# HGRN2 key transposition: turned keys moved from SBUF to SBUF by strips on the Sync and GpSimd DMA queues, with their semaphore counts

A Trainium2 kernel in raw Bass, reviewed for correctness before it was run.

## The reference

~~~python
import math
import jax, jax.numpy as jnp
from jax import lax
import numpy as np
D_MODEL = 1024
BATCH = 1
SEQ = 512
DEPTH = 2
N_MIXERS = 2
EXPAND = 2
D_INNER = EXPAND * D_MODEL
EPS = 1e-6
HG_DK = 128
HG_HEADS = D_INNER // HG_DK
HG_DV = D_INNER // HG_HEADS
HG_CHUNK = 32
ATT_HEAD_DIM = 128
ATT_HEADS = D_INNER // ATT_HEAD_DIM
DILATED_GROUPS = ((128, 1), (512, 4), (2048, 16))
N_GROUPS = len(DILATED_GROUPS)
ATT_BLOCK = 128
N_BUCKETS = 32
MAX_DISTANCE = 2048
N_A = (DEPTH + 1) // 2
N_B = DEPTH // 2
ATT_IN_COLS = (3 * N_GROUPS + 1) * D_INNER
HG_IN_COLS = 4 * D_INNER
kernel_name = "hgrn2_dilated_swa_interleaved_hybrid"
def rmsnorm(x, g):
    xf = x.astype(jnp.float32)
    y = xf * lax.rsqrt(jnp.mean(xf * xf, axis=-1, keepdims=True) + EPS)
    return (y * g.astype(jnp.float32)).astype(x.dtype)
def proj_cols(u, w, start, width):
    return u @ w[:, start:start + width]
def hgrn2_mixer(u, w_in, lb, norm_g, w_out):
    B, S, _ = u.shape
    W = D_INNER
    q = proj_cols(u, w_in, 0, W)
    f_pre = proj_cols(u, w_in, W, W)
    i_in = proj_cols(u, w_in, 2 * W, W)
    gate = proj_cols(u, w_in, 3 * W, W)
    f = lb + (1.0 - lb) * jax.nn.sigmoid(f_pre.astype(jnp.float32))
    log_f = jnp.log(f)
    k = 1.0 - f
    n_chunks = S // HG_CHUNK
    def chunks(t):
        t = t.astype(jnp.float32).reshape(B, n_chunks, HG_CHUNK, HG_HEADS, -1)
        return t.transpose(1, 0, 3, 2, 4)
    causal = jnp.tril(jnp.ones((HG_CHUNK, HG_CHUNK), dtype=bool))
    def step(state, xs):
        q_c, k_c, lf_c, v_c = xs
        b = jnp.cumsum(lf_c, axis=2)
        b_last = b[:, :, -1:, :]
        q_dec = q_c * jnp.exp(b)
        scores = jnp.einsum('bhcd,bhsd->bhcs', q_dec, k_c * jnp.exp(-b))
        scores = jnp.where(causal, scores, 0.0)
        o = (jnp.einsum('bhcs,bhse->bhce', scores, v_c)
             + jnp.einsum('bhcd,bhde->bhce', q_dec, state))
        state = (jnp.exp(b_last[:, :, 0, :])[..., None] * state
                 + jnp.einsum('bhcd,bhce->bhde', k_c * jnp.exp(b_last - b), v_c))
        return state, o
    s0 = jnp.zeros((B, HG_HEADS, HG_DK, HG_DV), jnp.float32)
    _, o = lax.scan(step, s0, (chunks(q), chunks(k), chunks(log_f), chunks(i_in)))
    o = o.transpose(1, 0, 3, 2, 4).reshape(B, S, HG_HEADS, HG_DV)
    o = o * lax.rsqrt(jnp.mean(o * o, axis=-1, keepdims=True) + EPS)
    o = o.reshape(B, S, D_INNER) * norm_g.astype(jnp.float32)
    y = o * jax.nn.silu(gate.astype(jnp.float32))
    return y.astype(u.dtype) @ w_out
def t5_bucket(dist):
    max_exact = N_BUCKETS // 2
    df = jnp.maximum(dist, 1).astype(jnp.float32)
    large = max_exact + (jnp.log(df / max_exact) / math.log(MAX_DISTANCE / max_exact)
                         * (N_BUCKETS - max_exact)).astype(jnp.int32)
    large = jnp.minimum(large, N_BUCKETS - 1)
    return jnp.where(dist < max_exact, dist, large)
def dilated_group(q, k, v, bias_table, window, dilation):
    B, S, H, E = q.shape
    d = dilation
    L = S // d
    n_blk = -(-L // ATT_BLOCK)
    Lp = n_blk * ATT_BLOCK
    sub_window = window // d
    def by_residue(t):
        t = t.reshape(B, L, d, H, E).transpose(0, 2, 1, 3, 4)
        return jnp.pad(t, ((0, 0), (0, 0), (0, Lp - L), (0, 0), (0, 0)))
    def banded(t):
        t = jnp.pad(t, ((0, 0), (0, 0), (ATT_BLOCK, 0), (0, 0), (0, 0)))
        t = t.reshape(B, d, n_blk + 1, ATT_BLOCK, H, E)
        return jnp.concatenate([t[:, :, :-1], t[:, :, 1:]], axis=3)
    qb = by_residue(q).reshape(B, d, n_blk, ATT_BLOCK, H, E)
    kb = banded(by_residue(k))
    vb = banded(by_residue(v))
    a = jnp.arange(ATT_BLOCK)[:, None]
    c = jnp.arange(2 * ATT_BLOCK)[None, :]
    rel = ATT_BLOCK + a - c
    band = (rel >= 0) & (rel <= sub_window)
    kpos = (jnp.arange(n_blk)[:, None, None] - 1) * ATT_BLOCK + c[None]
    mask = band[None] & (kpos >= 0)
    bucket = t5_bucket(jnp.maximum(rel, 0) * d)
    bias = bias_table[bucket].astype(jnp.float32).transpose(2, 0, 1)
    s = jnp.einsum('brnqhe,brnkhe->brnhqk', qb, kb,
                   preferred_element_type=jnp.float32) * (E ** -0.5) + bias
    s = jnp.where(mask[None, None, :, None], s, -1e30)
    m = jnp.max(s, axis=-1, keepdims=True)
    p = jnp.exp(s - m)
    den = jnp.sum(p, axis=-1)
    o = jnp.einsum('brnhqk,brnkhe->brnqhe', p, vb.astype(jnp.float32))
    o = o / den.transpose(0, 1, 2, 4, 3)[..., None]
    lse = (m[..., 0] + jnp.log(den)).transpose(0, 1, 2, 4, 3)
    o = o.reshape(B, d, Lp, H, E)[:, :, :L].transpose(0, 2, 1, 3, 4).reshape(B, S, H, E)
    lse = lse.reshape(B, d, Lp, H)[:, :, :L].transpose(0, 2, 1, 3).reshape(B, S, H)
    return o, lse
def dilated_attention_mixer(u, w_in, rel_bias, w_out):
    B, S, _ = u.shape
    W = D_INNER
    outs, lses = [], []
    for g, (window, dilation) in enumerate(DILATED_GROUPS):
        base = 3 * g * W
        q = proj_cols(u, w_in, base, W).reshape(B, S, ATT_HEADS, ATT_HEAD_DIM)
        k = proj_cols(u, w_in, base + W, W).reshape(B, S, ATT_HEADS, ATT_HEAD_DIM)
        v = proj_cols(u, w_in, base + 2 * W, W).reshape(B, S, ATT_HEADS, ATT_HEAD_DIM)
        table = rel_bias[:, g * ATT_HEADS:(g + 1) * ATT_HEADS]
        o, lse = dilated_group(q, k, v, table, window, dilation)
        outs.append(o)
        lses.append(lse)
    wts = jax.nn.softmax(jnp.stack(lses, axis=0), axis=0)
    o = jnp.einsum('gbsh,gbshe->bshe', wts, jnp.stack(outs, axis=0)).reshape(B, S, W)
    gate = proj_cols(u, w_in, 3 * N_GROUPS * W, W)
    y = o * jax.nn.silu(gate.astype(jnp.float32))
    return y.astype(u.dtype) @ w_out
def setup_inputs(seed: int = 0) -> dict:
    key = jax.random.key(seed)
    ks = jax.random.split(key, 10)
    f32 = jnp.float32
    x = jax.random.normal(ks[0], (BATCH, SEQ, D_MODEL), f32)
    ln_g = 1.0 + 0.02 * jax.random.normal(ks[1], (DEPTH, D_MODEL), f32)
    hg_w_in = jax.random.normal(ks[2], (N_A, D_MODEL, HG_IN_COLS), f32) * D_MODEL ** -0.5
    hg_lb_logits = 0.1 * jax.random.normal(ks[3], (DEPTH + 1, D_INNER), f32)
    hg_norm_g = 1.0 + 0.02 * jax.random.normal(ks[4], (N_A, D_INNER), f32)
    hg_w_out = jax.random.normal(ks[5], (N_A, D_INNER, D_MODEL), f32) * D_INNER ** -0.5
    att_w_in = jax.random.normal(ks[6], (N_B, D_MODEL, ATT_IN_COLS), f32) * D_MODEL ** -0.5
    att_w_out = jax.random.normal(ks[7], (N_B, D_INNER, D_MODEL), f32) * D_INNER ** -0.5
    rel_bias = 0.2 * jax.random.normal(ks[8], (N_BUCKETS, N_GROUPS * ATT_HEADS), f32)
    final_g = 1.0 + 0.02 * jax.random.normal(ks[9], (D_MODEL,), f32)
    return {"x": x, "ln_g": ln_g, "hg_w_in": hg_w_in, "hg_lb_logits": hg_lb_logits,
            "hg_norm_g": hg_norm_g, "hg_w_out": hg_w_out, "att_w_in": att_w_in,
            "att_w_out": att_w_out, "rel_bias": rel_bias, "final_g": final_g}
def reference(x, ln_g, hg_w_in, hg_lb_logits, hg_norm_g, hg_w_out, att_w_in, att_w_out,
              rel_bias, final_g):
    lower_bounds = jnp.cumsum(jax.nn.softmax(hg_lb_logits.astype(jnp.float32), axis=0), axis=0)
    h = x
    for i in range(DEPTH):
        u = rmsnorm(h, ln_g[i])
        j = i // N_MIXERS
        if i % N_MIXERS == 0:
            y = hgrn2_mixer(u, hg_w_in[j], lower_bounds[i], hg_norm_g[j], hg_w_out[j])
        else:
            y = dilated_attention_mixer(u, att_w_in[j], rel_bias, att_w_out[j])
        h = h + y.astype(h.dtype)
    return rmsnorm(h, final_g)
_drawn_inputs = setup_inputs
def setup_inputs(seed=0):
    import zlib
    import numpy as np
    out = dict(_drawn_inputs(seed))
    spreads = {}
    factors = {}
    for name, (base, spread) in spreads.items():
        noise = np.random.default_rng([zlib.crc32(name.encode()), seed]).standard_normal(out[name].shape)
        drawn = base * np.exp(spread * noise) if base else spread * noise
        out[name] = __import__('jax').numpy.asarray(drawn.astype(out[name].dtype))
    for name, factor in factors.items():
        out[name] = (out[name] * factor).astype(out[name].dtype)
    return out
~~~

## The kernel before

This version passed the check below.

Parts that the change does not touch are left out, as marked.

~~~python
import itertools
from contextlib import ExitStack
import numpy as np
import concourse.bass as bass
from concourse import mybir
F32 = mybir.dt.float32
F32R = mybir.dt.float32r
ALU = mybir.AluOpType
ACT = mybir.ActivationFunctionType
AX = mybir.AxisListType
ds = bass.ds
P = 128
S = 512
D = 1024
W = 2048
KT = D // P
H = W // P
HQ = 4
NQ = H // HQ
ST = S // P
CH = 32
NC = P // CH
GROUPS = 3
RES = 4
BUCKETS = 32
EPS = 1e-6
QSCALE = float(P) ** -0.5
MASKED = -1e30
LN_MAX = 2.0 ** 63
SLOTS = 4
TW = 1024
BANKS = 3
EXT = 384
class Layer:
    def __init__(self, tile0, event0, value0, per_head, groups):
        self.value0 = value0
        self.per_head, self.groups = per_head, groups
        self.tile0, self.event0 = tile0, event0
        self.pro = 4 * groups
        self.heads = HQ * per_head
        self.T = self.heads + self.pro + 4
        self.EV = self.heads + self.pro + 8
        assert self.T % SLOTS == 0 and self.EV % BANKS == 0 and tile0 % SLOTS == 0
        self.tiles = self.pro + (NQ - 1) * self.T + self.heads + 4
        self.events = self.pro + (NQ - 1) * self.EV + self.heads + 16
    def tile(self, q, n):
        first = self.tile0 + n + (0 if q is None else self.pro)
        off = 0 if q is None else q * self.T
        turn = 0 if q is None else q * (self.T // SLOTS)
        return off + first, first % SLOTS, turn + first // SLOTS
    def event(self, q, n):
        first = self.event0 + n + (0 if q is None else self.pro)
        off = 0 if q is None else q * self.EV
        turn = 0 if q is None else q * (self.EV // BANKS)
        return off + first, first % BANKS, turn + first // BANKS
    def kind(self, n, last):
        if n < self.heads:
            return "head", n // self.per_head, n % self.per_head
        n -= self.heads
        if not last:
# ... lines 61 to 66 left out
HG = Layer(0, 0, 0, 3, 1)
AT = Layer(HG.tiles, HG.events, 3 * NQ * HG.groups, 7, GROUPS)
HG_COLS = (1 * W, 0 * W, 3 * W)
AT_COLS = (0, W, 3 * W, 4 * W, 6 * W, 7 * W, 9 * W)
HG_VALUE = (2 * W,)
AT_VALUE = (2 * W, 5 * W, 8 * W)
IN_LOOP = (2, 0, 1)
F_, Q_, G_ = 0, 1, 2
Q0, K0, Q1, K1, Q2, K2, GA = range(7)
LINKS_HG = 4 * 5
LINKS_AT = 4 * 8
CLASSES = 4
MEM = P // CLASSES
PAIR = P + MEM
STEPS = P // (CLASSES * RES)
TILES = [(0, 0)] + [(b, c) for b in range(1, ST) for c in (b - 1, b)] + [(r, g) for g in (1, 2) for r in range(RES)]
NATURAL = 2 * ST - 1
TURNED = NATURAL + RES
BATCHES = [range(i, min(i + 4, TURNED)) for i in range(0, TURNED, 4)]
def program(nc, x, ln_g, hg_w_in, hg_lb, hg_norm, hg_w_out, at_w_in, at_w_out, rel_bias, final_g,
            consts, classes, relmask, out):
    ctx = ExitStack()
    with ctx:
        def sb(name, shape, dt=F32):
            return ctx.enter_context(nc.sbuf_tensor(name, shape, dt))
        def sem(name):
            return ctx.enter_context(nc.semaphore(name))
        x_v = x.rearrange("(t p) d -> t p d", p=P)
        out_v = out.rearrange("(t p) d -> t p d", p=P)
        w_in = {HG: hg_w_in.rearrange("(k p) n -> p k n", p=P), AT: at_w_in.rearrange("(k p) n -> p k n", p=P)}
        w_out = {HG: hg_w_out.rearrange("(k p) n -> p k n", p=P), AT: at_w_out.rearrange("(k p) n -> p k n", p=P)}
        ext_dram = nc.dram_tensor("ext_rows", [GROUPS, H, EXT], F32, kind="Internal").ap()
        bias_dram = nc.dram_tensor("bias_tiles", [H, P, 4 * P], F32, kind="Internal").ap()
        keys_dram = nc.dram_tensor("turned_keys", [P, NC, (ST - 1) * CH], F32, kind="Internal").ap()
        nat_dram = nc.dram_tensor("natural_stats", [2, S], F32, kind="Internal").ap()
        res_dram = nc.dram_tensor("residue_stats", [2, S], F32, kind="Internal").ap()
        param = sb("param", [P, 80])
        lb = sb("lb", [P, H])
        ident = sb("ident", [P, P])
        causal = sb("causal", [P, 2, P])
        restart = sb("restart", [P, S])
        ones = sb("ones", [P, P])
        ones_r = sb("ones_r", [P, P], F32R)
        u = {"hi": sb("u_hi", [P, KT, S], F32R), "lo": sb("u_lo", [P, KT, S], F32R)}
        hT = sb("hT", [P, KT, S])
        raw = sb("raw", [P, SLOTS, TW])
        w = {"hi": sb("w_hi", [P, SLOTS, TW], F32R), "lo": sb("w_lo", [P, SLOTS, TW], F32R)}
        y = {"hi": sb("y_hi", [P, HQ, S], F32R), "lo": sb("y_lo", [P, HQ, S], F32R)}
        v_sb = [sb(f"v{g}", [P, ST, S]) for g in range(GROUPS)]
        y_f = sb("y_f", [P, S])
        eg = sb("eg", [P, S])
        sg = sb("sg", [P, S])
        tmp = sb("tmp", [P, 2, S])
        osq_hi, osq_lo = sb("osq_hi", [P, S], F32R), sb("osq_lo", [P, S], F32R)
        osq = {"hi": osq_hi[:, :], "lo": osq_lo[:, :]}
        rstd = sb("rstd", [P, S])
        rows = sb("rows", [P, 10, S])
        ef, fg, kk, lnf, bb, eb, enb, kend, turned_row, sT = [rows[:, i, :] for i in range(10)]
        turned_keys = turned_row[:, 0:(ST - 1) * P].rearrange("p (q n b) -> p q n b", q=NC, n=CH)
        sq_sum = rows[:, 0, :]
        qx = sb("qx", [P, ST, NC + 1, NC, CH])
        aft = sb("aft", [P, S])
        kT = sb("kT", [P, P, ST - 1])
        keys_of = lambda b: kT[:, :, b]
        state = sb("state", [P, ST - 1, P])
        qk = sb("qk", [P, 6, S])
# ... lines 133 to 161 left out
        def q_steps(b, r, j, n):
            at = ((b * (NC + 1) + r) * NC + j) * CH
            return bass.AP(qx_flat.tensor, qx_flat.offset + at, [list(qx_flat.ap[0]), [(NC + 1) * CH, n], [1, CH]])
        relb_sb = bias_n[0:H, 0:GROUPS * BUCKETS]
        fg_bc = v_sb[0][:, 0:2, :].rearrange("p a b -> p (a b)")
        proj = [ctx.enter_context(nc.psum_tensor(f"proj{i}", [P, S], F32)) for i in range(BANKS)]
        inner = [ctx.enter_context(nc.psum_tensor(f"inner{i}", [P, S], F32)) for i in range(5)]
# ... lines 169 to 172 left out
        const_loaded = [sem(f"const_loaded{i}") for i in range(8)]
        loaded = [sem(f"loaded{i}") for i in range(SLOTS)]
        bank_free = [sem(f"bank_free{i}") for i in range(BANKS)]
        def sems(names):
            return [sem(n) for n in names.split()]
        ones_ready, ones_r_ready, eps_ready, x_T, x_copied = sems("ones_ready ones_r_ready eps_ready x_T x_copied")
        x_squared, x_rstd_step, x_rstd, diag_ready, rstd_spread = sems("x_squared x_rstd_step x_rstd diag_ready rstd_spread")
        param_T, param_ready, lb_step, lb_exp = sems("param_T param_ready lb_step lb_exp")
        gain_T, gain_ready, half_hi_ready, half_w_ready = sems("gain_T gain_ready half_hi_ready half_w_ready")
        ext_ready, ext_stored, bias_stored = sems("ext_ready ext_stored bias_stored")
        sp_met, pool_met = sems("sp_met pool_met")
        hi_ready, w_ready, value_tile_done, proj_done = sems("hi_ready w_ready value_tile_done proj_done")
        raw_hi_ready, raw_ready = sems("raw_hi_ready raw_ready")
        sq_ready, sq_added, feature_sums = sems("sq_ready sq_added feature_sums")
        rcol_step, rcol_ready, rstd_step = sems("rcol_step rcol_ready rstd_step")
        rstd_ready, u_made, u_hi_ready, u_ready = sems("rstd_ready u_made u_hi_ready u_ready")
        link_hg, link_at = sems("link_hg link_at")
        sigf_bounded, sigf_step, sigf_ready = sems("sigf_bounded sigf_step sigf_ready")
        sigma_bounded, sigma_step, sigma_ready = sems("sigma_bounded sigma_step sigma_ready")
        f_ready, lnf_ready, b_ready, eb_ready = sems("f_ready lnf_ready b_ready eb_ready")
        q_ready, keys_ready, scores_done, sT_ready = sems("q_ready keys_ready scores_done sT_ready")
        kend_ready = sem("kend_ready")
        keys_turned, keys_stored, keys_loaded = sems("keys_turned keys_stored keys_loaded")
        kT_done, kT_ready, U_done, state_ready = sems("kT_done kT_ready U_done state_ready")
        squared, osq_hi_ready, osq_ready = sems("squared osq_hi_ready osq_ready")
        osum_done, orstd_step, orstd_ready = sems("osum_done orstd_step orstd_ready")
        O_done, y_made, y_hi_ready, y_ready = sems("O_done y_made y_hi_ready y_ready")
        nat_done, res_done, nat_logits = sems("nat_done res_done nat_logits")
        res_logits, nat_probs, res_probs, bias_used = sems("res_logits nat_probs res_probs bias_used")
        stat_a, stat_b, merge_in, merge_exp = sems("stat_a stat_b merge_in merge_exp")
        scaled, T_done, T_even, T_odd = sems("scaled T_done T_even T_odd")
        spread_out = sem("spread_out")
        blocks_turned, pT_moved = sems("blocks_turned pT_moved")
        r_moved = [sem(f"r_moved{s}") for s in range(ST)]
        v_moved = [sem(f"v_moved{s}") for s in range(ST)]
        v_turned = [sem(f"v_turned{i}") for i in range(2)]
        fin_T, fin_base, fin_sq, fin_step, fin_rstd, fin_ready = sems("fin_T fin_base fin_sq fin_step fin_rstd fin_ready")
        fin_gained, fin_scaled = sems("fin_gained fin_scaled")
        bias_loaded = [sem("bias_n_loaded"), sem("bias_r_loaded")]
        out_stored = [sem(f"out_stored{i}") for i in range(2 * ST)]
        def head(q, h):
            return q * HQ + h
        OWN_KEYS = 2
        def by_transfer(last, h):
            return not (last and h >= HQ - OWN_KEYS)
        def square_of(transfer):
            return tmp[:, 0, :] if transfer else enb[:, :]
        def own_keys(g):
            return g - (H - OWN_KEYS) + 1
        def quads(eng, body):
            with eng.Fori(0, NQ - 1) as q:
                body(q, False)
            body(NQ - 1, True)
        def wait_turn(eng, met, signal, value):
            eng.wait_ge(signal, value)
            eng.sem_inc(met, 1)
        def wait_emptied(eng, layer, q, e):
            _, bank, before = layer.event(q, e)
            eng.wait_ge(bank_free[bank], before + 1)
        def wait_tile_done(eng, layer, q, n, last):
            if q is None:
                kind, group, part = "value", n // 4, n % 4
                count, e = layer.value0 + 3 * group + part + 1, 4 * group + 3
            else:
                kind, group, part = layer.kind(n, last)
                count = layer.value0 + 3 * layer.groups * (q + 1) + 3 * group + part + 1
                e = {"head": n, "value": layer.heads + 4 * group + 3,
                     "out": layer.heads + (8 if last else layer.pro) + 2 * part + 1}[kind]
            if kind == "value" and part < 3:
                eng.wait_ge(value_tile_done, count)
            else:
                eng.wait_ge(proj_done, layer.event(q, e)[0] + 1)
        def value_bank(layer, q, e):
            first = 0 if q is None else layer.heads
# ... lines 247 to 263 left out
        def _(sp):
            def tile_source(layer, q, kind, group, part, in_loop):
                if kind == "head":
                    cols = (HG_COLS if layer is HG else AT_COLS)[part]
                    return w_in[layer][:, :, ds(head(q, group) * P + cols, P)], KT
                if kind == "value":
                    col = HG_VALUE[0] if layer is HG else AT_VALUE[IN_LOOP[group] if in_loop else group]
                    return w_in[layer][:, 2 * part:2 * part + 2, ds(q * (HQ * P) + col, HQ * P)], 2
                return w_out[layer][:, ds(q * HQ, HQ), part * 2 * P:(part + 1) * 2 * P], HQ
            def load(slot, source, k):
                sp.dma_start(raw[:, slot, :].rearrange("p (k n) -> p k n", k=k), source).then_inc(loaded[slot], 16)
            def load_after(layer, q, n, last):
                number, slot, _ = layer.tile(q, n)
                ahead = n + SLOTS
                if q is None:
                    where = (None, "value", ahead // 4, ahead % 4) if ahead < layer.pro else \
                        (0, *layer.kind(ahead - layer.pro, False))
                elif ahead < layer.quad_tiles(last):
                    what = layer.kind(ahead, last)
                    where = (q + 1 if what[0] == "value" else q, *what)
                elif not last:
                    where = (q + 1, *layer.kind(ahead - layer.T, False))
                elif layer is HG:
                    where, layer = (None, "value", 0, ahead - layer.quad_tiles(last)), AT
                else:
                    return
                wait_turn(sp, sp_met, w_ready, number + 1)
                load(slot, *tile_source(layer, 0 if where[0] is None else where[0], *where[1:], where[0] is not None))
            def load_x(t):
                sp.dma_start(nat[t].rearrange("p a b -> p (a b)"), x_v[t]).then_inc(x_loaded[t], 16)
            load_x(0)
            sp.dma_start(ident[:, :], consts[:, 0:P]).then_inc(const_loaded[0], 16)
            sp.dma_start(prow[0:16, P:2 * P], ln_g.rearrange("r (h p) -> (r h) p", p=P)).then_inc(const_loaded[3], 16)
            for t in range(1, ST):
                load_x(t)
            for n in range(1, SLOTS):
                load(n, *tile_source(HG, 0, "value", 0, n, False))
            sp.dma_start(prow[0:48, 0:P], hg_lb.rearrange("r (h p) -> (r h) p", p=P)).then_inc(const_loaded[1], 16)
            sp.dma_start(prow[48:64, 0:P], hg_norm.rearrange("r (h p) -> (r h) p", p=P)).then_inc(const_loaded[2], 16)
            sp.dma_start(causal[:, :, :].rearrange("p a b -> p (a b)"), consts[:, P:3 * P]).then_inc(const_loaded[4], 16)
            sp.dma_start(restart[:, :], consts[:, 3 * P:3 * P + S]).then_inc(const_loaded[4], 16)
            sp.dma_start(ext_sb, relmask).then_inc(const_loaded[6], 16)
            sp.dma_start(same_class[:, :], classes).then_inc(const_loaded[7], 16)
            with nc.allow_non_contiguous_dma("bias table with the heads on partitions"):
                sp.dma_start(relb_sb, rel_bias.rearrange("b (g h) -> h (b g)", g=GROUPS)).then_inc(const_loaded[5], 16)
            for layer in (HG, AT):
                for n in range(layer.pro):
                    load_after(layer, None, n, False)
                def body(q, last):
                    for n in range(layer.quad_tiles(last)):
                        load_after(layer, q, n, last)
                quads(sp, body)
            sp.wait_ge(O_done, 2 * H)
            sp.dma_start(fg_bc, final_g.rearrange("(a d) -> a d", a=1).broadcast_to([P, D])).then_inc(const_loaded[0], 16)
            own = [i for i in range(2 * ST) if i != 2 * ST - 2]
            for n, i in enumerate(own):
                sp.wait_ge(fin_ready, n + 1)
                sp.dma_start(out_v[i // 2, :, (i % 2) * S:(i % 2 + 1) * S], nat[i // 2][:, i % 2, :])\
                    .then_inc(out_stored[i], 16)
            for s in out_stored:
                sp.wait_ge(s, 16)
            sp.wait_ge(ext_stored, 16)
        @block.gpsimd
        def _(pool):
            nc.gpsimd.memset(ones[:, :], 1.0).then_inc(ones_ready, 1)
            def load_bias(g):
                pool.dma_start(bias_n[:, :], bias_dram[ds(g, 1), :, 0:2 * P].rearrange("a p n -> p (a n)"))\
                    .then_inc(bias_loaded[0], 16)
                pool.dma_start(bias_r[:, :], bias_dram[ds(g, 1), :, 2 * P:2 * P + PAIR].rearrange("a p n -> p (a n)"))\
                    .then_inc(bias_loaded[1], 16)
            pool.wait_ge(const_loaded[5], 16)
            pool.wait_ge(const_loaded[6], 16)
            def turn_chunks(q):
                for s in (1, 3):
                    _, bank, filled = HG.event(q, s + (0 if q is None else HG.heads))
                    wait_turn(pool, pool_met, bank_free[bank], filled + 1)
                    for c in range(NC):
                        pool.dma_start(v_sb[0][c * CH:(c + 1) * CH, s, :],
                                       staged_hg[(NC - 1 - c) * CH:(NC - c) * CH, s // 2, :]).then_inc(v_turned[s // 2], 16)
            runs = list(bias_runs())
            for n, (g, bucket, first, count) in enumerate(runs):
                if n == len(runs) // 2:
                    turn_chunks(None)
                run = slice(g * EXT + first, g * EXT + first + count)
                ins = nc.gpsimd.tensor_scalar(ext_sb[:, run], ext_sb[:, run],
                                              relb_sb[:, bucket * GROUPS + g:bucket * GROUPS + g + 1], None, ALU.add)
            ins.then_inc(ext_ready, 1)
            def move_keys(q, h):
                wait_turn(pool, pool_met, keys_turned, head(q, h) + 1)
                pool.dma_start(keys_dram, turned_keys.rearrange("p q n b -> p q (n b)")).then_inc(keys_stored, 16)
                wait_turn(pool, pool_met, keys_stored, 16 * (head(q, h) + 1))
                for c in range(NC):
                    pool.dma_start(kT[c * CH:(c + 1) * CH, :, :].rearrange("t (i n) b -> t i (n b)", i=NC),
                                   keys_dram[:, c, :].rearrange("(i t) n -> t i n", t=CH)).then_inc(keys_loaded, 16)
            def hg_body(q, last):
                for h in range(HQ):
                    if by_transfer(last, h):
                        move_keys(q, h)
                if not last:
                    turn_chunks(q)
            quads(pool, hg_body)
            pool.wait_ge(ext_ready, 1)
            pool.dma_start(ext_dram.rearrange("g h e -> h g e"),
                           ext_sb.rearrange("h (g e) -> h g e", g=GROUPS)).then_inc(ext_stored, 16)
            pool.wait_ge(ext_stored, 16)
            pool.dma_start(bias_dram[:, :, 0:2 * P], bass.AP(ext_dram.tensor, P - 1, [[EXT, H], [-1, P], [1, 2 * P]]))\
                .then_inc(bias_stored, 16)
            for c in range(CLASSES):
                own = slice(c * MEM, (c + 1) * MEM)
                pool.dma_start(bias_dram[:, own, 2 * P:3 * P],
                               bass.AP(ext_dram.tensor, H * EXT + 2 * P - 1 - c, [[EXT, H], [-CLASSES, MEM], [1, P]]))\
                    .then_inc(bias_stored, 16)
                pool.dma_start(bias_dram[:, own, 3 * P:3 * P + MEM],
                               bass.AP(ext_dram.tensor, 2 * H * EXT + 2 * P - 1, [[EXT, H], [-1, MEM], [1, MEM]]))\
                    .then_inc(bias_stored, 16)
            pool.wait_ge(bias_stored, 16 * (1 + 2 * CLASSES))
            load_bias(0)
            def move_classes(q, steps):
                for s in steps:
                    _, bank, filled = AT.event(q, (2 * ST if q is None else AT.heads) + s)
                    wait_turn(pool, pool_met, bank_free[bank], filled + 1)
                    for c in range(CLASSES):
                        for r in range(RES):
                            own = c * MEM + s * STEPS
                            pool.dma_start(v_sb[2][own:own + STEPS, r, :],
                                           staged(q, 2, s)[c * RES + r::CLASSES * RES, :]).then_inc(v_moved[s], 16)
            def move_residues(q):
                for s in range(ST):
                    _, bank, filled = AT.event(q, ST + s if q is None else AT.heads + 2 * ST + s)
                    wait_turn(pool, pool_met, bank_free[bank], filled + 1)
                    for r in range(RES):
                        pool.dma_start(v_sb[1][s * MEM:(s + 1) * MEM, r, :], staged(q, 1, s)[r::RES, :])\
                            .then_inc(r_moved[s], 16)
            move_residues(None)
            move_classes(None, range(ST))
            def move_blocks(q, h):
                wait_turn(pool, pool_met, blocks_turned, q * HQ + h + 1)
                for i in range(NC):
                    for j in range(NC):
                        pool.dma_start(pT_far[j * CH:(j + 1) * CH, i, :, :], turned[i * CH:(i + 1) * CH, j, :, :])\
                            .then_inc(pT_moved, 16)
            def body(q, last):
                for h in range(HQ):
                    g = head(q, h)
                    if h:
                        move_blocks(q, h - 1)
                    if not (last and h == HQ - 1):
                        wait_turn(pool, pool_met, bias_used, 2 * g + 2)
                        load_bias(g + 1)
                if not last:
                    move_blocks(q, HQ - 1)
                    wait_turn(pool, pool_met, O_done, H + head(q, HQ - 1) + 1)
                    move_classes(q, range(2))
                    move_residues(q)
                    move_classes(q, range(2, ST))
            quads(pool, body)
        @block.tensor
        def _(pe):
# ... lines 422 to 427 left out
            def head_tile(layer, q, n, half, first=False):
                number, slot, _ = layer.tile(q, n)
# ... lines 430 to 440 left out
            def values(layer, q, group, s, half):
# ... lines 442 to 446 left out
                for i in range(2 * half, 2 * half + 2):
                    number, slot, _ = layer.tile(q, first + i)
# ... lines 449 to 460 left out
            def value_step(layer, group, k, s):
                number, slot, _ = layer.tile(None, 4 * group + k // 2)
# ... lines 463 to 487 left out
            def out_column(layer, q, tile, event, c, heads):
                number, slot, _ = layer.tile(q, tile)
# ... lines 490 to 492 left out
                for k in heads:
                    if c == 0:
                        pe.wait_ge(y_ready, (0 if layer is HG else H) + head(q, k) + 1)
                    at = (2 * k + c % 2) * P
                    ins = split_matmuls(proj[bank], lambda a: w[a][:, slot, at:at + P],
# ... lines 498 to 507 left out
            def last_head_rows(t, half):
                h = HQ - 1
                first = AT.heads + 2 * half
                slot = AT.tile(NQ - 1, first)[1]
                if t == 0:
                    pe.wait_ge(w_ready, AT.tile(NQ - 1, first + 1)[0] + 1)
# ... lines 514 to 598 left out
            def scores(g, transfer):
                pe.wait_ge(keys_ready, g + 1)
                for b in range(ST):
                    for c in range(NC):
                        own = strip(b, c)
                        to = p_sc[own, b * P + c * CH:(b + 1) * P].rearrange("p (j c) -> p j c", c=CH)
                        ins = nc.tensor.matmul(to, aft[:, b * P + c * CH:b * P + (c + 1) * CH],
                                               q_steps(b, 0, c, NC - c), start=True, stop=True)
                ins.then_inc(scores_done, 1)
                if transfer:
                    return
                pe.wait_ge(kend_ready, g + 1)
                for c in range(NC):
                    nc.tensor.matmul(p_kT[strip(1, c), P:2 * P], kend[:, P + c * CH:P + (c + 1) * CH], ident[:, :],
                                     start=True, stop=True)
                for b in range(0, ST - 1, 2):
                    ins = nc.tensor.transpose(p_kT[:, b * P:(b + 1) * P], kend[:, b * P:(b + 1) * P], ident[:, :])
                ins.then_inc(kT_done, 1)
            def updates(g, h, transfer):
                if h == 0:
                    for turned in v_turned:
                        pe.wait_ge(turned, (g // HQ + 1) * 16 * NC)
                if transfer:
                    pe.wait_ge(keys_loaded, 16 * NC * (g + 1))
                else:
                    pe.wait_ge(kT_ready, own_keys(g))
                for b in range(ST - 1):
                    ins = nc.tensor.matmul(p_U[:, b * P:(b + 1) * P], keys_of(b), v_sb[0][:, b, h * P:(h + 1) * P],
                                           start=True, stop=True)
                ins.then_inc(U_done, 1)
            def outputs(g, h):
                pe.wait_ge(q_ready, g + 1)
                pe.wait_ge(sT_ready, g + 1)
                pe.wait_ge(state_ready, g + 1)
                for b in range(ST):
                    s = slice(b * P, (b + 1) * P)
                    ins = nc.tensor.matmul(p_O[:, s], v_sb[0][:, b, h * P:(h + 1) * P], sT[:, s],
                                           start=True, stop=(b == 0))
                    if b:
                        ins = nc.tensor.matmul(p_O[:, s].rearrange("p (j c) -> p j c", c=CH), state[:, b - 1, :],
                                               q_steps(b, 1, 0, NC), start=False, stop=True)
                ins.then_inc(O_done, 1)
            def norm_sum(g):
                pe.wait_ge(osq_ready, g + 1)
                nc.tensor.matmul(p_ss[:, :], ones_r[:, :], osq["hi"], start=True, stop=False)
# ... lines 644 to 654 left out
            def hg_body(q, last):
                for h in range(HQ):
                    for half in range(2 * HG.per_head):
                        head_tile(HG, q, HG.per_head * h + half // 2, half % 2, first=(h == 0 and half < 2))
                        if h:
                            recurrence(head(q, h - 1), h - 1, half, by_transfer(last, h - 1))
                for half in range(KT):
                    if last:
                        out_column(HG, q, HG.heads + half // 2, HG.heads + half, half, range(HQ - 1))
                    else:
                        values(HG, q, 0, half // 2, half % 2)
                    recurrence(head(q, HQ - 1), HQ - 1, half, by_transfer(last, HQ - 1))
                out_projection(HG, q, last)
            quads(pe, hg_body)
# ... lines 669 to 757 left out
            def at_body(q, last):
                for h in range(HQ):
                    for half in range(2 * AT.per_head):
                        head_tile(AT, q, AT.per_head * h + half // 2, half % 2)
                        if h:
                            attention(head(q, h - 1), q, h - 1, half - 1, last)
                        if half == 2 * K1:
                            natural_logits(q, h)
                        elif half == 2 * GA and h == 0:
                            residue_logits(head(q, h), q, h)
                for half in range(KT if last else 2 * AT.pro):
                    if last:
                        out_column(AT, q, AT.heads + half // 2, AT.heads + half, half, range(HQ - 1))
                        attention(head(q, HQ - 1), q, HQ - 1, half - 1, last)
                    else:
                        if half == 2 * (2 * ST - 1):
                            pe.wait_ge(res_logits, head(q, HQ - 1) + 1)
                        values(AT, q, half // 8, half // 2 % 4, half % 2)
                        attention(head(q, HQ - 1), q, HQ - 1, half - 1, last)
                out_projection(AT, q, last)
            quads(pe, at_body)
        @block.scalar
        def _(act):
            def split_hi(layer, q, n, last):
                number, slot, use = layer.tile(q, n)
                if layer is AT and last and n + SLOTS >= layer.quad_tiles(True):
                    return
                act.wait_ge(loaded[slot], use * 16 + 32)
                wait_tile_done(act, layer, q, n, last)
                nc.scalar.activation(w["hi"][:, slot, :], raw[:, slot, :], ACT.Copy).then_inc(hi_ready, 1)
            def copy_values(layer, q, group, e):
# ... lines 789 to 793 left out
                if layer is AT and group:
                    move_values(q, group, e, s, bank)
                    return
                to = v_sb[group][:, s, :]
                if layer is HG and s % 2:
                    to = staged_hg[:, s // 2, :]
                    if q is not None:
                        act.wait_ge(v_turned[s // 2], (q + 1) * 16 * NC)
                nc.scalar.activation(to, value_bank(layer, q, e)[:, :], ACT.Copy,
                                     scale=cols[:, 8 + s:9 + s] if raw_u else 1.0)\
                    .then_inc(bank_free[bank], 1)
# ... lines 805 to 916 left out
            def kT_copy(g):
                act.wait_ge(kT_done, own_keys(g))
                nc.scalar.activation(kT[:, :, :].rearrange("p n b -> p b n"),
                                     p_kT[:, 0:(ST - 1) * P].rearrange("p (b n) -> p b n", n=P), ACT.Copy)\
                    .then_inc(kT_ready, 1)
# ... lines 922 to 939 left out
            def hg_body(q, last):
                for h in range(HQ):
                    g, before = head(q, h), head(q, h - 1) if h else None
                    late, soon = h and by_transfer(last, h - 1), h and not by_transfer(last, h - 1)
                    number, bank, _ = HG.event(q, 3 * h + F_)
                    if soon:
# ... lines 946 to 973 left out
                    if late:
                        y_high(before, h - 1)
                    if h == HQ - 1 and not by_transfer(last, h):
                        kT_copy(g)
                    sigmoid(g)
                g = head(q, HQ - 1)
                square(g, by_transfer(last, HQ - 1))
                if not last:
                    copy_values(HG, q, 0, HG.heads)
# ... lines 983 to 1040 left out
            def at_body(q, last):
                for h in range(HQ):
                    g, before = head(q, h), head(q, h - 1) if h else None
                    for i in range(7):
                        number, bank, _ = AT.event(q, 7 * h + i)
# ... lines 1046 to 1080 left out
                    load_residue(g)
                g = head(q, HQ - 1)
                merge_exps(g)
                if last:
# ... lines 1085 to 1123 left out
        def _(dve):
            def split_lo(layer, q, n, last):
                if layer is AT and last and n + SLOTS >= layer.quad_tiles(True):
                    return
                number, slot, _ = layer.tile(q, n)
                dve.wait_ge(hi_ready, number + SLOTS + 1)
                nc.vector.tensor_tensor(w["lo"][:, slot, :], raw[:, slot, :], w["hi"][:, slot, :].bitcast(F32),
                                        ALU.subtract).then_inc(w_ready, 1)
# ... lines 1132 to 1275 left out
            def turn_keys(g):
                dve.wait_ge(kend_ready, g + 1)
                blocks = kend.rearrange("p (b q n) -> p b q n", q=NC, n=CH)
                nc.vector.transpose(turned_keys[:, :, :, 0:ST - 1:2].rearrange("p q n b -> p b q n"), blocks[:, 0:ST - 1:2, :, :])
                last_first = bass.AP(turned_keys.tensor, turned_keys.offset + (NC - 1) * (ST - 1) * CH + 1,
                                     [list(turned_keys.ap[0]), [-(ST - 1) * CH, NC], [ST - 1, CH]])
                nc.vector.transpose(last_first, blocks[:, 1, :, :]).then_inc(keys_turned, 1)
            def decays(link, q, h, g, low_before, transfer):
                number, bank, _ = HG.event(q, 3 * h + Q_)
                chunk = lambda t: t[:, :].rearrange("p (b j c) -> p b j c", b=ST, j=NC)
                A = chunk(eb)[:, :, :, CH - 1:CH]
# ... lines 1287 to 1368 left out
            def hg_body(q, last):
# ... lines 1370 to 1375 left out
                for h in range(HQ):
                    g, before = head(q, h), head(q, h - 1) if h else None
                    late, soon = h and by_transfer(last, h - 1), h and not by_transfer(last, h - 1)
                    if h:
                        gate(HG, q, h - 1, before, 3 * (h - 1) + G_)
# ... lines 1381 to 1390 left out
                    if soon:
                        hg_output(link, before)
                    decays(link, q, h, g, soon, by_transfer(last, h))
                    split_lo(HG, q, 3 * h + Q_, last)
                    if late:
# ... lines 1396 to 1398 left out
                    if late:
                        y_low(before, h - 1)
                g = head(q, HQ - 1)
                gate(HG, q, HQ - 1, g, 3 * (HQ - 1) + G_)
                if last:
# ... lines 1404 to 1406 left out
                if last:
                    add_out(HG, q, HG.heads + 1, 1)
                    add_out(HG, q, HG.heads + 2, 2)
                osq_low(g, by_transfer(last, HQ - 1))
                if last:
                    add_out(HG, q, HG.heads + 3, 3)
# ... lines 1413 to 1619 left out
def kernel(**inputs):
# ... lines 1621 to 1631 left out
    args = [nc.dram_tensor(n, v.shape, F32, kind="ExternalInput").ap() for n, v in arrays.items()]
    out = nc.dram_tensor("out", (S, D), F32, kind="ExternalOutput").ap()
# ... lines 1634 to 1637 left out
~~~

## The change

The turned keys of each recurrence head used to go out to a DRAM scratch and come back as four strided loads. This version drops that round trip: sixteen 32-partition block DMAs carry `turned_keys` straight into `kT`. GpSimd issues the strips for the first two chunks and Sync issues the other two between its weight loads. The tensor engine waits for all sixteen completions per head on `keys_loaded`.

~~~diff
--- before.py
+++ after.py
@@ -96,9 +96,8 @@
         w_in = {HG: hg_w_in.rearrange("(k p) n -> p k n", p=P), AT: at_w_in.rearrange("(k p) n -> p k n", p=P)}
         w_out = {HG: hg_w_out.rearrange("(k p) n -> p k n", p=P), AT: at_w_out.rearrange("(k p) n -> p k n", p=P)}
         ext_dram = nc.dram_tensor("ext_rows", [GROUPS, H, EXT], F32, kind="Internal").ap()
         bias_dram = nc.dram_tensor("bias_tiles", [H, P, 4 * P], F32, kind="Internal").ap()
-        keys_dram = nc.dram_tensor("turned_keys", [P, NC, (ST - 1) * CH], F32, kind="Internal").ap()
         nat_dram = nc.dram_tensor("natural_stats", [2, S], F32, kind="Internal").ap()
         res_dram = nc.dram_tensor("residue_stats", [2, S], F32, kind="Internal").ap()
         param = sb("param", [P, 80])
         lb = sb("lb", [P, H])
@@ -191,9 +190,9 @@
         sigma_bounded, sigma_step, sigma_ready = sems("sigma_bounded sigma_step sigma_ready")
         f_ready, lnf_ready, b_ready, eb_ready = sems("f_ready lnf_ready b_ready eb_ready")
         q_ready, keys_ready, scores_done, sT_ready = sems("q_ready keys_ready scores_done sT_ready")
         kend_ready = sem("kend_ready")
-        keys_turned, keys_stored, keys_loaded = sems("keys_turned keys_stored keys_loaded")
+        keys_turned, keys_loaded = sems("keys_turned keys_loaded")
         kT_done, kT_ready, U_done, state_ready = sems("kT_done kT_ready U_done state_ready")
         squared, osq_hi_ready, osq_ready = sems("squared osq_hi_ready osq_ready")
         osum_done, orstd_step, orstd_ready = sems("osum_done orstd_step orstd_ready")
         O_done, y_made, y_hi_ready, y_ready = sems("O_done y_made y_hi_ready y_ready")
@@ -216,8 +215,13 @@
         def by_transfer(last, h):
             return not (last and h >= HQ - OWN_KEYS)
         def square_of(transfer):
             return tmp[:, 0, :] if transfer else enb[:, :]
+        def move_strips(eng, to):
+            for c in to:
+                for i in range(NC):
+                    eng.dma_start(kT[c * CH:(c + 1) * CH, i * CH:(i + 1) * CH, :],
+                                  turned_keys[i * CH:(i + 1) * CH, c, :, :]).then_inc(keys_loaded, 16)
         def own_keys(g):
             return g - (H - OWN_KEYS) + 1
         def quads(eng, body):
             with eng.Fori(0, NQ - 1) as q:
@@ -311,8 +315,12 @@
                     load_after(layer, None, n, False)
                 def body(q, last):
                     for n in range(layer.quad_tiles(last)):
                         load_after(layer, q, n, last)
+                        h = (n - SLOTS) // HG.per_head
+                        if layer is HG and n - SLOTS == h * HG.per_head and h < HQ and by_transfer(last, h):
+                            wait_turn(sp, sp_met, keys_turned, head(q, h) + 1)
+                            move_strips(sp, range(NC // 2, NC))
                 quads(sp, body)
             sp.wait_ge(O_done, 2 * H)
             sp.dma_start(fg_bc, final_g.rearrange("(a d) -> a d", a=1).broadcast_to([P, D])).then_inc(const_loaded[0], 16)
             own = [i for i in range(2 * ST) if i != 2 * ST - 2]
@@ -349,13 +357,9 @@
                                               relb_sb[:, bucket * GROUPS + g:bucket * GROUPS + g + 1], None, ALU.add)
             ins.then_inc(ext_ready, 1)
             def move_keys(q, h):
                 wait_turn(pool, pool_met, keys_turned, head(q, h) + 1)
-                pool.dma_start(keys_dram, turned_keys.rearrange("p q n b -> p q (n b)")).then_inc(keys_stored, 16)
-                wait_turn(pool, pool_met, keys_stored, 16 * (head(q, h) + 1))
-                for c in range(NC):
-                    pool.dma_start(kT[c * CH:(c + 1) * CH, :, :].rearrange("t (i n) b -> t i (n b)", i=NC),
-                                   keys_dram[:, c, :].rearrange("(i t) n -> t i n", t=CH)).then_inc(keys_loaded, 16)
+                move_strips(pool, range(NC // 2))
             def hg_body(q, last):
                 for h in range(HQ):
                     if by_transfer(last, h):
                         move_keys(q, h)
@@ -618,9 +622,9 @@
                 if h == 0:
                     for turned in v_turned:
                         pe.wait_ge(turned, (g // HQ + 1) * 16 * NC)
                 if transfer:
-                    pe.wait_ge(keys_loaded, 16 * NC * (g + 1))
+                    pe.wait_ge(keys_loaded, 16 * NC * NC * (g + 1))
                 else:
                     pe.wait_ge(kT_ready, own_keys(g))
                 for b in range(ST - 1):
                     ins = nc.tensor.matmul(p_U[:, b * P:(b + 1) * P], keys_of(b), v_sb[0][:, b, h * P:(h + 1) * P],
~~~

## The check

The check is the build for the chip, then a run in the instruction-level simulator with its race detector on. The run must end, and the outputs must be finite and agree with the reference within bounds. The ways it can end:

A. it passes
B. a data race: two accesses to the same memory (SBUF, PSUM or DRAM) that nothing orders, a PSUM bank conflict among them
C. a semaphore race: a wait that different increments can meet, or an increment or clear that is not ordered with a wait and can change what the wait sees
D. deadlock or hang: instructions wait on each other for ever, whether the build finds the cycle, the simulator stops, or the run times out
E. NaN or inf turns up in an output or on the way
F. wrong values: finite, but they differ from the reference by more than the check allows
G. a read of memory that was never written or still holds another tile's data, or an access out of bounds
H. the build refuses the kernel: no space, an operand or instruction that the hardware rules do not allow, or a check of the builder such as low-precision accumulation
I. the chip stops the program with an error

## The review, before the run

**Layout.** The old pair of transfers gave `kT[32c+t, 32i+n, b] = turned_keys[32i+t, c, n, b]`. `move_strips` writes `kT[c*CH:(c+1)*CH, i*CH:(i+1)*CH, :]` from `turned_keys[i*CH:(i+1)*CH, c, :, :]`, which is the same map. Both sides are [32, 32, 3] with partitions in dim 0 and contiguous rows. Dtypes match, and `move_blocks` already uses such cross-partition SBUF copies. Safe.

**Intended count.** Each head has 4·4 DMAs of 16, so 256. Pool supplies 128 and SP 128, against `16 * NC * NC * (g + 1)`. This balances if each side moves each head exactly once.

**Intended reuse.** The next head's transfers start only after its `keys_turned`. The old kernel also depended on the chain `keys_loaded`, `updates`, `U_done`, DVE before `turned_keys` and `kT` were reused. Removing `keys_stored` leaves that chain intact, because the new DMAs that read `turned_keys` signal `keys_loaded` themselves. The last two heads still take `kT_copy`, and `move_keys` on Pool is still guarded by `by_transfer`.

**SP condition, the place that deserves the least trust.** The code computes `h = (n - SLOTS) // HG.per_head` and tests `n - SLOTS == h * HG.per_head and h < HQ and by_transfer(last, h)`. HG has `per_head` 3 and `SLOTS` is 4.
- The wanted trips are n = 4, 7, 10, 13, giving h = 0..3.
- The test has no lower bound. At n = 1, `n - SLOTS` is -3, floor division gives h = -1, and -1·3 equals -3.
- `-1 < HQ` holds. `by_transfer(last, -1)` is true even in the last quad, since -1 is not at least 2.
- n = 0, 2 and 3 do not divide, so there is exactly one extra move per quad.

**What the extra move does in quad 0.** `load_after` at n = 1 has number 5 and waits for `w_ready` ≥ 6. The split of tile 5 belongs to the prologue's value work, long before head 0. The next wait is `keys_turned` ≥ `head(0,-1)+1`, which is 0 and passes at once. SP then starts eight DMAs that read chunks 2 and 3 of `turned_keys` and write partitions 64–127 of `kT`.

- Data: DVE's first `turn_keys(0)` waits only on `kend_ready`, then transposes into the same `turned_row`. No wait orders that write after the extra DMAs' reads; their only completion signal is `keys_loaded`, which DVE has not observed by then. The real strips for head 0 later write the same `kT` rows, also with nothing between. The Trainium skill's "DMA: Bandwidth & Descriptors" says that the same queue does not order two DMAs' writes, so SP issuing both is no protection.
- Semaphore: 128 extra arrives on `keys_loaded` before head 0. PE's wait for 256 can then be met by the extra 128 plus any 128 of the real 256, so `updates(0)` may read `kT` with half its strips missing. Each further quad adds another 128 of surplus.
- Uninitialised bytes: unless an alias in the omitted lines wrote row 8 of `rows`, the extra read takes bytes that nothing has written. This is the earliest event in time.

In later quads the extra move waits for `keys_turned` ≥ 4q and copies the previous head's keys again, with no order against the next head's transposes.

**Deadlock.** For the real trips, SP at n = 4+3h has already issued the load for tile n+4, so DVE has weights ahead while SP waits for `keys_turned`. Surplus increments only release waits earlier. No cycle found.

**Build.** No removed name is used in the shown code, and the slices are within bounds.

**Order of failure.** DVE's write of `turned_keys` for head 0 comes before PE's wait on `keys_loaded`. The unordered memory access should therefore be reported before the semaphore ambiguity. If the detector judges semaphores first, or the simulator refuses the unwritten read, the letter changes.

Chances: A 3%, B 55%, C 19%, D 2%, E 6%, F 3%, G 10%, H 1%, I 1%.

Forecast: B

## The result

The version failed with a data race.

~~~text
RaceCondition: Single-core race (core 0)
WRITE(rows) without proper synchronization with prior op READ(rows) that updates keys_loaded to 16, but this WRITE only waited on keys_loaded >= 0. The prior op is SDMA packets on HWDGE queue of SP (qSPDynamicHW) engines 0,1,2,3,4,5,6,7,8,9,10,11,12,13,14,15 (#22 on engine 0).
Prior Instruction I-111 :  SP DMACopy out=[dt.float32@kT_set+24576:[[384, 32], [1, 96]]] in=[dt.float32@rows_set+4288:[[5120, 32], [1, 96]]] queue=qSPDynamicHW mode=Copy oob_is_err=True cce_op=AluOpType.bypass single_packet=False ant_dge_precooked=False  update:S[keys_loaded]+=16
Current Instruction I-7910 : DVE StreamTranspose wait:S[kend_ready]>=R[DVE_tmp_7860] out=[dt.float32@rows_set+4096:[[5120, 128], [2, 2], [3, 128]]] in=[dt.float32@rows_set+3584:[[5120, 128], [256, 2], [1, 128]]] 
~~~

## The repair

A later version passed the same check. Against the failing version:

~~~diff
--- before.py
+++ after.py
@@ -185,19 +185,19 @@
         sq_ready, sq_added, feature_sums = sems("sq_ready sq_added feature_sums")
         rcol_step, rcol_ready, rstd_step = sems("rcol_step rcol_ready rstd_step")
         rstd_ready, u_made, u_hi_ready, u_ready = sems("rstd_ready u_made u_hi_ready u_ready")
         link_hg, link_at = sems("link_hg link_at")
         sigf_bounded, sigf_step, sigf_ready = sems("sigf_bounded sigf_step sigf_ready")
         sigma_bounded, sigma_step, sigma_ready = sems("sigma_bounded sigma_step sigma_ready")
         f_ready, lnf_ready, b_ready, eb_ready = sems("f_ready lnf_ready b_ready eb_ready")
         q_ready, keys_ready, scores_done, sT_ready = sems("q_ready keys_ready scores_done sT_ready")
         kend_ready = sem("kend_ready")
-        keys_turned, keys_loaded = sems("keys_turned keys_loaded")
+        keys_turned, keys_low, keys_high = sems("keys_turned keys_low keys_high")
         kT_done, kT_ready, U_done, state_ready = sems("kT_done kT_ready U_done state_ready")
         squared, osq_hi_ready, osq_ready = sems("squared osq_hi_ready osq_ready")
         osum_done, orstd_step, orstd_ready = sems("osum_done orstd_step orstd_ready")
         O_done, y_made, y_hi_ready, y_ready = sems("O_done y_made y_hi_ready y_ready")
         nat_done, res_done, nat_logits = sems("nat_done res_done nat_logits")
         res_logits, nat_probs, res_probs, bias_used = sems("res_logits nat_probs res_probs bias_used")
         stat_a, stat_b, merge_in, merge_exp = sems("stat_a stat_b merge_in merge_exp")
         scaled, T_done, T_even, T_odd = sems("scaled T_done T_even T_odd")
         spread_out = sem("spread_out")
@@ -210,23 +210,23 @@
         bias_loaded = [sem("bias_n_loaded"), sem("bias_r_loaded")]
         out_stored = [sem(f"out_stored{i}") for i in range(2 * ST)]
         def head(q, h):
             return q * HQ + h
         OWN_KEYS = 2
         def by_transfer(last, h):
             return not (last and h >= HQ - OWN_KEYS)
         def square_of(transfer):
             return tmp[:, 0, :] if transfer else enb[:, :]
-        def move_strips(eng, to):
+        def move_strips(eng, to, moved):
             for c in to:
                 for i in range(NC):
                     eng.dma_start(kT[c * CH:(c + 1) * CH, i * CH:(i + 1) * CH, :],
-                                  turned_keys[i * CH:(i + 1) * CH, c, :, :]).then_inc(keys_loaded, 16)
+                                  turned_keys[i * CH:(i + 1) * CH, c, :, :]).then_inc(moved, 16)
         def own_keys(g):
             return g - (H - OWN_KEYS) + 1
         def quads(eng, body):
             with eng.Fori(0, NQ - 1) as q:
                 body(q, False)
             body(NQ - 1, True)
         def wait_turn(eng, met, signal, value):
             eng.wait_ge(signal, value)
             eng.sem_inc(met, 1)
@@ -311,21 +311,21 @@
             with nc.allow_non_contiguous_dma("bias table with the heads on partitions"):
                 sp.dma_start(relb_sb, rel_bias.rearrange("b (g h) -> h (b g)", g=GROUPS)).then_inc(const_loaded[5], 16)
             for layer in (HG, AT):
                 for n in range(layer.pro):
                     load_after(layer, None, n, False)
                 def body(q, last):
                     for n in range(layer.quad_tiles(last)):
                         load_after(layer, q, n, last)
                         h = (n - SLOTS) // HG.per_head
-                        if layer is HG and n - SLOTS == h * HG.per_head and h < HQ and by_transfer(last, h):
+                        if layer is HG and n - SLOTS == h * HG.per_head and 0 <= h < HQ and by_transfer(last, h):
                             wait_turn(sp, sp_met, keys_turned, head(q, h) + 1)
-                            move_strips(sp, range(NC // 2, NC))
+                            move_strips(sp, range(NC // 2, NC), keys_high)
                 quads(sp, body)
             sp.wait_ge(O_done, 2 * H)
             sp.dma_start(fg_bc, final_g.rearrange("(a d) -> a d", a=1).broadcast_to([P, D])).then_inc(const_loaded[0], 16)
             own = [i for i in range(2 * ST) if i != 2 * ST - 2]
             for n, i in enumerate(own):
                 sp.wait_ge(fin_ready, n + 1)
                 sp.dma_start(out_v[i // 2, :, (i % 2) * S:(i % 2 + 1) * S], nat[i // 2][:, i % 2, :])\
                     .then_inc(out_stored[i], 16)
             for s in out_stored:
@@ -352,19 +352,19 @@
             for n, (g, bucket, first, count) in enumerate(runs):
                 if n == len(runs) // 2:
                     turn_chunks(None)
                 run = slice(g * EXT + first, g * EXT + first + count)
                 ins = nc.gpsimd.tensor_scalar(ext_sb[:, run], ext_sb[:, run],
                                               relb_sb[:, bucket * GROUPS + g:bucket * GROUPS + g + 1], None, ALU.add)
             ins.then_inc(ext_ready, 1)
             def move_keys(q, h):
                 wait_turn(pool, pool_met, keys_turned, head(q, h) + 1)
-                move_strips(pool, range(NC // 2))
+                move_strips(pool, range(NC // 2), keys_low)
             def hg_body(q, last):
                 for h in range(HQ):
                     if by_transfer(last, h):
                         move_keys(q, h)
                 if not last:
                     turn_chunks(q)
             quads(pool, hg_body)
             pool.wait_ge(ext_ready, 1)
             pool.dma_start(ext_dram.rearrange("g h e -> h g e"),
@@ -617,19 +617,20 @@
                                      start=True, stop=True)
                 for b in range(0, ST - 1, 2):
                     ins = nc.tensor.transpose(p_kT[:, b * P:(b + 1) * P], kend[:, b * P:(b + 1) * P], ident[:, :])
                 ins.then_inc(kT_done, 1)
             def updates(g, h, transfer):
                 if h == 0:
                     for turned in v_turned:
                         pe.wait_ge(turned, (g // HQ + 1) * 16 * NC)
                 if transfer:
-                    pe.wait_ge(keys_loaded, 16 * NC * NC * (g + 1))
+                    pe.wait_ge(keys_low, 8 * NC * NC * (g + 1))
+                    pe.wait_ge(keys_high, 8 * NC * NC * (g + 1))
                 else:
                     pe.wait_ge(kT_ready, own_keys(g))
                 for b in range(ST - 1):
                     ins = nc.tensor.matmul(p_U[:, b * P:(b + 1) * P], keys_of(b), v_sb[0][:, b, h * P:(h + 1) * P],
                                            start=True, stop=True)
                 ins.then_inc(U_done, 1)
             def outputs(g, h):
                 pe.wait_ge(q_ready, g + 1)
                 pe.wait_ge(sT_ready, g + 1)
~~~

## Why

**The fault.** The cause is the new condition in the Sync loop:

`h = (n - SLOTS) // HG.per_head`
`if layer is HG and n - SLOTS == h * HG.per_head and h < HQ and by_transfer(last, h):`

With `SLOTS` 4 and `per_head` 3, the intended trips are n = 4, 7, 10 and 13. The test also accepts n = 1. There `n - SLOTS` is -3, floor division gives h = -1, and -1·3 equals -3. `h < HQ` holds, and `by_transfer(last, -1)` is true even in the last quad. Each of the four quads therefore issues eight DMAs too many.

**How the message comes about.** In the first quad the extra trip waits for `keys_turned` ≥ `head(0, -1) + 1`, which is 0. The strongest wait before it on SP is `load_after`'s `w_ready` ≥ 6. SP then copies from `turned_keys` before any head has produced keys.

The reported instruction fits this trip:
- Its output is `kT_set+24576`. Rows of `kT` hold 384 words, so this is partition 64, that is c = 2.
- Its input is `rows_set+4288`, which is `turned_row` at 4096 plus 192 = 2·96, again c = 2, with i = 0. That is the first DMA of SP's `range(NC // 2, NC)`.
- It raises `keys_loaded` to 16, so nothing had incremented that semaphore before it. The trip n = 4 comes after the eight extra DMAs on the same engine, and its first DMA should not be the one that makes the count 16.

The later write is the first transpose in `turn_keys`. Its output is `rows_set+4096` and its wait is on `kend_ready`. Nothing DVE has waited on covers the extra read, so the checker reports `only waited on keys_loaded >= 0`. For a real transfer the chain runs through PE's wait on `keys_loaded`. The extra transfer lies outside it.

**The second effect, which this message does not report.** Each quad adds 8·16 = 128 surplus increments to `keys_loaded`. After two extra moves the surplus is 256, a whole head. Heads 0 to 3 plus the surplus give 1024 + 256 = 1280, which is PE's threshold for head 4. `updates(4)` could then pass with none of its own strips landed.

**The repair.** `0 <= h < HQ` removes the extra trip, and with it both the unordered read and the surplus. This is a cure: the transfer that should not exist is no longer generated, and the later version passed.

Splitting `keys_loaded` into `keys_low` and `keys_high` does not remove the reported race. With the split alone, n = 1 would still read `turned_keys` before DVE's transpose (not run). The new numbers are consistent: eight DMAs of 16 per side give 128 per head, and `8 * NC * NC` is 128. The `moved` argument of `move_strips` and the two waits in `updates` belong to that split.

**Not settled.** No run shows the bound alone. The evidence does not say whether the checker would also have objected to two DMA queues sharing one semaphore. By the arithmetic the shared count balances once the extra trip is gone, since 256 per head needs all sixteen DMAs and the next head's moves wait for its own `keys_turned`, provided DVE raises that only after PE's wait for this head has passed. The middle of the chain back to DVE is in lines left out, so the passing run vouches for it.

## On a chip

It could do harm on a chip: the surplus increments can let PE's wait on `keys_loaded` pass before a head's strips are in `kT`, so the state update could multiply old or partly moved keys, with no error raised. This rests on the code's arithmetic and on the Trainium skill's "DMA: Bandwidth & Descriptors", by which a semaphore only counts completions and two DMAs on one queue are not ordered. How often the timing would expose it was not run.

## The review in hindsight

The review was right on both the cause and the letter. The deciding step was to evaluate the new SP condition at every small n instead of only at the wanted trips: "at n = 1, `n - SLOTS` is -3, floor division gives h = -1, and -1·3 equals -3". It then checked that `by_transfer(last, -1)` is true and that the wait becomes `keys_turned` ≥ 0.

It also named the pair the tool reported, SP's extra read of `turned_keys` and DVE's first `turn_keys` write, because the latter "waits only on `kend_ready`". It chose between the data race and the semaphore surplus by asking which came first, and the run agreed.

## What to carry to other kernels

When work is slipped into another loop at a shifted index, evaluate the guard at every trip, including those below the shift: Python's floor division can let a negative index pass an equality test. An index of -1 also turns a wait for `index + 1` into a wait for 0, which holds nothing back. One surplus DMA group can do two kinds of damage: its access can lie outside the ordering chain built for the real ones, and its increments can let a counted wait pass early.
